# A change to a kernel

A Trainium2 kernel in raw Bass. Each change is traced through the code before it is run; then its result is given, and at the end why.

## The inputs

From the reference program:

~~~python
D_MODEL = 1024
BATCH = 1
SEQ = 256
DEPTH = 2
CTX_LEN = 256
GRID_W = 64
FOURIER_WIDTH = D_MODEL // 4
FOURIER_GROUPS = 4
FOURIER_GROUP_DIM = FOURIER_WIDTH // FOURIER_GROUPS
POOL_WINDOWS = (2, 4, 8, 16)
POOL_WIDTH = D_MODEL // 4
POOL_GROUP_DIM = POOL_WIDTH // len(POOL_WINDOWS)
HEAD_DIM = 64
Q_WIDTH = D_MODEL // 2
N_HEADS = Q_WIDTH // HEAD_DIM
N_KV_HEADS = N_HEADS // 4
GQA_GROUP = N_HEADS // N_KV_HEADS
KV_WIDTH = N_KV_HEADS * HEAD_DIM
ROPE_THETA = 10000.0
ROPE_AX_FREQS = HEAD_DIM // 4
Q_BLOCK = 128
N_BRANCHES = 3
OFF_P = FOURIER_WIDTH
OFF_Q = OFF_P + POOL_WIDTH
OFF_K = OFF_Q + Q_WIDTH
OFF_V = OFF_K + KV_WIDTH
OFF_G = OFF_V + KV_WIDTH
IN_COLS = OFF_G + N_BRANCHES * D_MODEL
PEER_HEADS = 8
PEER_KEYS = 128
PEER_EXPERTS = PEER_KEYS * PEER_KEYS
PEER_TOPK = 16
PEER_KEY_DIM = 128
PEER_QDIM = 2 * PEER_KEY_DIM
PEER_CHUNK = 128
EPS = 1e-6
MIX_WIDTH = 2 * D_MODEL
BLOCK = 128
SWA_HEADS = (MIX_WIDTH // 4) // HEAD_DIM
SWA_WINDOW = 128
def setup_inputs(seed=0):
    out = dict(first_inputs(seed))
    for name, value in second_inputs(seed + 1).items():
        if name != "x":
            out[name + "_2"] = value
    return out
def setup_inputs(seed=0):
    import zlib
    import numpy as np
    out = dict(_drawn_inputs(seed))
    spreads = {}
    factors = {'ctx': 2.732,
     'norm_mix': 4.743,
     'pool_scale': 6.209,
     'q_norm': 8.0,
     'k_norm': 8.0,
     'norm_ffn': 3.415,
     'swa_sinks_2': 8.0,
     'ssm_norm_w_2': 3.658,
     'norm_xq_w_2': 8.0,
     'norm_mem_w_2': 8.0}
    for name, (base, spread) in spreads.items():
        noise = np.random.default_rng([zlib.crc32(name.encode()), seed]).standard_normal(out[name].shape)
        drawn = base * np.exp(spread * noise) if base else spread * noise
        out[name] = jnp.asarray(drawn.astype(out[name].dtype))
    for name, factor in factors.items():
        out[name] = (out[name] * factor).astype(out[name].dtype)
    return out
~~~

## The kernel

This version passes the check below. Parts that the changes do not touch are left out, as marked.

~~~python
from contextlib import ExitStack
from itertools import islice
import numpy as np
import concourse.bass as bass
from concourse import mybir
from concourse.alu_op_type import AluOpType as ALU
ACT = mybir.ActivationFunctionType
F32 = mybir.dt.float32
U32 = mybir.dt.uint32
I32 = mybir.dt.int32
AX = mybir.AxisListType.X
P = 128
DM = 1024
KD = DM // P
# ... lines 15 to 39 left out
class Signal:
    def __init__(self, nc, name):
        self.sem = nc.alloc_semaphore(name)
        self.total = 0
        self.base = 0
        self.watch = None
    def one(self, by=1):
        self.total += by
        return self.sem, by
    def at(self, n):
        if self.watch:
            self.watch(n)
        return self.sem, self.base + n
# ... lines 53 to 72 left out
    ch = np.arange(64)
# ... lines 74 to 77 left out
    inv = (10000.0 ** (-np.arange(16, dtype=np.float32) / 16)).astype(np.float32)
# ... lines 79 to 86 left out
    inv = (1.0 / (10000.0 ** (np.arange(0, 64, 2, dtype=np.float32) / 64))).astype(np.float32)
# ... lines 88 to 90 left out
def build_kernel(nc, io, out):
# ... lines 92 to 96 left out
    turned = area("turned", KD * 512)
# ... lines 98 to 116 left out
    soft = area("soft", 512)
    psum = nc.alloc_psum_tensor("psum", [P, 8, 512], F32)
    ident, ones, iota16 = common[:, 0:128], common[:, 128:256], common[:, 256:272]
    def signal(name):
        return Signal(nc, name)
    products = signal("products")
    read_v, read_a = signal("read_v"), signal("read_a")
    step_v, step_a = signal("step_v"), signal("step_a")
    ready_v, ready_a, ready_g = signal("ready_v"), signal("ready_a"), signal("ready_g")
    filled, emptied = signal("filled"), signal("emptied")
    gated, scaled = signal("gated"), signal("scaled")
# ... lines 128 to 144 left out
    def open_stage():
        for s in every:
            s.base = s.total
    def chain(eng, step, ins):
        ins.then_inc(*step.one())
        eng.wait_ge(*step.now())
# ... lines 151 to 173 left out
        for b, (c0, c1) in enumerate(((0, 512), (512, 1024), (1024, 1280))):
# ... lines 175 to 203 left out
        c0, n = 512 * W2_END, W2_TOKEN_COLS - 512 * W2_END
# ... lines 205 to 207 left out
        for half in range(2):
# ... lines 209 to 315 left out
    def hosted():
        return host[0] and host[0].block
# ... lines 318 to 329 left out
    def run_stage(tensor=None, vector=None, scalar=None, sync=None):
# ... lines 331 to 449 left out
        def vector(dve):
            dve.memset(columns, 0.0).then_inc(*step_v.one())
            dve.wait_ge(*step_v.now())
            for a, rows in enumerate(heights):
                dve.wait_ge(*products.at(a + 1))
                c0 = a * P if a < 2 else 2 * P
                chain(dve, step_v, dve.tensor_copy(columns[:, c0:c0 + rows], psum[:, a, 0:rows]))
            for name in ("conv_w_2", "conv_b_2"):
                c0, n = where[name]
                chain(dve, step_v, dve.tensor_scalar(columns[:, c0:c0 + n], columns[:, c0:c0 + n], HALVED, None, ALU.mult))
# ... lines 460 to 535 left out
        c0 = where["ada_b"][0] + 48 * l
# ... lines 537 to 545 left out
        rows = soft[0:2, 0:512]
# ... lines 547 to 745 left out
        before = read_a.now()
        def tensor(pe):
            if hosted():
                pe.wait_ge(*before)
            for i in range(len(gate_list)):
                if i % 4 == 0:
                    yield 0
                pe.wait_ge(*ready_v.at(i + 1))
                pe.matmul(psum[:, i // 4, 128 * (i % 4):128 * (i % 4) + 128], ones, diag[i % 3],
                          start=True, stop=True).then_inc(*products.one())
        def vector(dve):
            for i, (w, s, k) in enumerate(gate_list):
                if i >= 3:
                    dve.wait_ge(*products.at(i - 2))
                dve.tensor_scalar(diag[i % 3], ident, mods_v[:, 8 * (2 + 3 * w) + k, s:s + 1], None, ALU.mult).then_inc(*ready_v.one())
        def scalar(act):
            for q in range(len(gate_list) // 4):
                act.wait_ge(*products.at(4 * q + 4))
                w, s, k = gate_list[4 * q]
                act.copy(gate_row(w, s)[:, P * k:P * k + 512], psum[:, q, :]).then_inc(*read_a.one())
# ... lines 766 to 771 left out
        def vector(dve):
            dve.wait_ge(sums.summed.sem, ADA_BLOCKS - ADA_FIRST)
            chain(dve, step_v, dve.tensor_tensor(
                out=mods_v[:, 16:48, :], in0=psum[:, 6, 32:96].rearrange("p (j s) -> p j s", s=2),
                in1=ada_bias(0, 16, 48, 2), op=ALU.add))
            gates(dve)
            make_gain(dve, 0, 1, 2)
# ... lines 779 to 788 left out
        chain(dve, step_v, dve.tensor_tensor(out=mods_v[:, j0:j1, 0:1], in0=raw[:, j0:j1, 0:1],
                                             in1=ada_bias(1, j0, j1, 1), op=ALU.add))
    def rest_of_second(sums, j0, j1, count):
        open_stage()
        def vector(dve):
            add_rest_of_second(dve, sums, j0, j1, count)
            make_gain(dve, 1, 1, 1)
        run_stage(vector=vector)
# ... lines 797 to 802 left out
        def vector(dve):
            for j0, j1, ns in ((0, 16, 2), (16, 24, 1)):
                chain(dve, step_v, dve.tensor_copy(mods_v[:, j0:j1, 0:ns], second_mods[:, j0:j1, 0:ns]))
            gates(dve)
            make_gain(dve, 1, 0, 2)
# ... lines 808 to 824 left out
    def norm_stage(tiles, gain, shift, place=None, sync=None):
        open_stage()
        n, nb = len(tiles), banks()
        def scalar(act):
            for i, t in enumerate(tiles):
                act.activation(mixed_v[:, t, :], stream[:, t, :], ACT.Square,
                               accum_out=stats[:, t:t + 1]).then_inc(*ready_a.one())
            for g in range(2 * n) if hosted() else range(1, 2 * n, 2):
                yield g + 1
                act.wait_ge(*products.at(g + 1))
                for q in range(4):
                    k, t = 4 * (g % 2) + q, tiles[g // 2]
                    ins = act.activation(turned_s[t // 2 if place is None else place][:, k, (t % 2) * P:(t % 2) * P + P], psum[:, g % nb, q * P:q * P + P], ACT.Identity,
                                         scale=gain(k, t), bias=shift(k, t) if shift else 0.0)
                ins.then_inc(*read_a.one())
        def vector(dve):
            for i0 in range(0, n, 2):
                t = tiles[i0]
                yield 5.0
                dve.wait_ge(*ready_a.at(i0 + 2))
                inverse_root(dve, stats[:, 16 + t:18 + t], stats[:, t:t + 2], stats[:, 32:38], DM)
                for t in tiles[i0:i0 + 2]:
                    dve.tensor_scalar(mixed_v[:, t, :], stream[:, t, :], stats[:, 16 + t:17 + t], None,
                                      ALU.mult).then_inc(*ready_v.one())
# ... lines 849 to 858 left out
        def tensor(pe):
            for g in range(2 * n):
                t = tiles[g // 2]
                yield g + 1
                pe.wait_ge(*ready_v.at(g // 2 + 1))
                if g >= nb:
                    pe.wait_ge(*(read_v if g % 2 == 0 else read_a).at((g - nb) // 2 + 1))
                for q in range(4):
                    k = 4 * (g % 2) + q
                    mm = pe.transpose(psum[:, g % nb, q * P:q * P + P], mixed_v[:, t, k * P:k * P + P], ident)
                mm.then_inc(*products.one())
# ... lines 870 to 873 left out
        def tensor(pe):
            for g, (sources, _) in enumerate(groups):
                yield g + 1
                if g >= nb and hosted():
                    pe.wait_ge(*read_a.at(g - nb + 1))
                elif g >= nb:
                    pe.wait_ge(*(read_v if g % 2 == 0 else read_a).at((g - nb) // 2 + 1))
                for q, src in enumerate(sources):
                    mm = pe.transpose(psum[:, g % nb, q * P:q * P + P], src, ident)
                mm.then_inc(*products.one())
# ... lines 884 to 898 left out
        def scalar(act):
            for g in range(len(groups)) if hosted() else range(1, len(groups), 2):
                yield g + 1
                act.wait_ge(*products.at(g + 1))
                for c0, w, dst, scale in groups[g][1]:
                    src = psum[:, g % nb, c0:c0 + w]
                    if len(dst.shape) == 3:
                        src = src.rearrange("p (a b) -> p a b", a=dst.shape[1])
                    ins = act.activation(dst, src, ACT.Copy, scale=scale)
                ins.then_inc(*read_a.one())
        run_stage(tensor, vector, scalar, sync)
    class RawTurn:
# ... lines 911 to 914 left out
        def tensor(self, pe):
            for i, (half, t) in enumerate(self.groups):
                for q in range(4):
                    k = 4 * half + q
                    mm = pe.transpose(psum[:, i, q * P:q * P + P], stream[:, t, k * P:k * P + P], ident)
                mm.then_inc(*products.one())
        def await_half(self, pe, half):
# ... lines 922 to 928 left out
        def vector(self, dve):
            for i, (half, t) in enumerate(self.groups[:-1]):
                dve.wait_ge(*products.at(i + 1))
                for q in range(4):
                    k = 4 * half + q
                    ins = dve.tensor_scalar(self.home[:, k, t * P:t * P + P], psum[:, i, q * P:q * P + P],
                                            self.gain(k, t), None, ALU.mult)
                ins.then_inc(*read_v.one())
            dve.wait_ge(*ready_a.at(2))
        def scalar(self, act):
            if len(self.tiles) > 1:
                self.squares(act)
            i, (half, t) = self.count - 1, self.groups[-1]
            act.wait_ge(*products.at(i + 1))
            for q in range(4):
                k = 4 * half + q
                ins = act.activation(self.home[:, k, t * P:t * P + P], psum[:, i, q * P:q * P + P], ACT.Copy, scale=self.gain(k, t))
            ins.then_inc(*read_a.one())
            if len(self.tiles) == 1:
                self.squares(act)
        def squares(self, act):
            for t in range(2):
                act.activation(mixed_v[:, t, :], stream[:, t, :], ACT.Square,
                               accum_out=stats[:, t:t + 1]).then_inc(*ready_a.one())
# ... lines 953 to 955 left out
    def roots_ahead(copies=()):
        def vector(dve):
            inverse_root(dve, roots, stats[:, 0:2], stats[:, 32:38], DM)
            for t in range(2):
                dve.tensor_scalar(roots_diag[:, t, :], ident, roots[:, t:t + 1], None, ALU.mult).then_inc(*ready_v.one())
            dve.wait_ge(*filled.at(1))
            chain(dve, emptied, dve.tensor_copy(roots_row, psum[:, 7, 0:256]))
        def scalar(act):
            act.wait_ge(*ready_v.at(2))
            for dst, src, t in copies:
                act.activation(dst, src, ACT.Copy, scale=roots[:, t:t + 1])
        def tensor(pe):
            pe.wait_ge(*ready_v.at(2))
            for t in range(2):
                mm = pe.matmul(psum[:, 7, t * P:t * P + P], ones, roots_diag[:, t, :], start=True, stop=True)
            mm.then_inc(*filled.one())
        return vector, scalar, tensor
    def linear_stage(jobs, beside=None, sync=None, ahead=None, turn=None):
# ... lines 974 to 976 left out
        for job in jobs:
            keys, kind, items, lhs, dst = job
# ... lines 979 to 981 left out
        order = {"v": turn.count - 1 if turn else 0, "a": 1 if turn else 0}
# ... lines 983 to 989 left out
        def product(g):
            return products.at((turn.count if turn else 0) + after(g) + 1)
        def tensor(pe):
# ... lines 993 to 995 left out
            for job in jobs:
                keys, kind, items, lhs, dst = job
# ... lines 998 to 1008 left out
                for j, w in enumerate(weights):
                    pe.wait_ge(*landing[len(used)])
                    for q, it in enumerate(items):
# ... lines 1012 to 1015 left out
                        if ahead and len(ahead) > 2 and b == 7:
                            pe.wait_ge(*emptied.at(1))
# ... lines 1018 to 1039 left out
        def vector(dve):
# ... lines 1041 to 1047 left out
            for g, (job, it, e) in enumerate(groups):
# ... lines 1049 to 1052 left out
                dve.wait_ge(*product(g))
# ... lines 1054 to 1068 left out
                else:
                    d = dst(it)
                    scale = 1.0
                    if isinstance(d, tuple):
                        d, scale = d
                    if job[1] == "scaled":
                        dve.scalar_tensor_tensor(out=d, in0=psum[:, g % nb, 0:256], scalar=scale, in1=roots_row,
                                                 op0=ALU.mult, op1=ALU.mult).then_inc(*read_v.one())
                        continue
                    dve.tensor_scalar(d, psum[:, g % nb, 0:d.shape[1]], scale, None, ALU.mult).then_inc(*read_v.one())
        def scalar(act):
# ... lines 1080 to 1084 left out
            for g, (job, it, e) in enumerate(groups):
                if e != "a":
                    continue
# ... lines 1088 to 1090 left out
                act.wait_ge(*product(g))
                d = job[4](it)
                scale = 1.0
                if isinstance(d, tuple):
                    d, scale = d
                act.activation(d, psum[:, g % nb, 0:d.shape[1]], ACT.Copy, scale=scale).then_inc(*read_a.one())
            for _ in others:
                pass
        run_stage(tensor, vector, scalar, sync)
# ... lines 1100 to 1103 left out
    sims_area = proj[:, 3072:7168]
    row_slots = ([lent[:, DM * u:DM * u + DM] for u in range(4)]
                 + [turned[:, DM * u:DM * u + DM] for u in range(2)]
# ... lines 1107 to 1110 left out
    four_t, pool_t, attn_t = ([v[:, c0:c1, :] for v in lifted_s] for c0, c1 in ((0, 2), (2, 4), (4, 8)))
# ... lines 1112 to 1114 left out
    def branch_stage(l, s):
        open_stage()
        units = range(2)
        turned_f = mixed[:, 2048 * s:2048 * s + 1024].rearrange("p (u n) -> p u n", u=2)
        pooled = mixed[:, 2048 * s + 1024:2048 * s + 1536].rearrange("p (u n) -> p u n", u=2)
        def tensor(pe):
            for u, ch in enumerate(units):
                yield 2 * u + 1
                for i, table in enumerate((c_len, s_len)):
                    for k in range(2):
# ... lines 1125 to 1133 stand in the diff
                mm.then_inc(*products.one())
            for u, ch in enumerate(units):
                yield 2 * len(units) + 2 * u + 1
                pe.wait_ge(*read_v.at(u + 1))
                pe.matmul(psum[:, 2 * u, 0:256], c_ch, turned_f[:, u, 0:256], start=True, stop=False)
                pe.matmul(psum[:, 2 * u, 0:256], s_ch, turned_f[:, u, 256:512], start=False, stop=True).then_inc(*products.one())
                pe.wait_ge(*read_a.at(u + 1))
                pe.matmul(psum[:, 2 * u + 1, 0:256], pool_blocks[:, (2 * l + ch) * P:(2 * l + ch + 1) * P], pooled[:, u, :],
                          start=True, stop=True).then_inc(*products.one())
        def vector(dve):
            for u in range(len(units)):
                yield 4.0
                dve.wait_ge(*products.at(2 * u + 1))
                dve.tensor_copy(turned_f[:, u, :], psum[:, 2 * u, :]).then_inc(*read_v.one())
            for u, ch in enumerate(units):
                yield 4.0
                dve.wait_ge(*products.at(2 * len(units) + 2 * u + 1))
                dve.tensor_copy(four_t[s][:, ch, :], psum[:, 2 * u, 0:256]).then_inc(*read_v.one())
        def scalar(act):
            for u in range(len(units)):
                yield 2 * u + 2
                act.wait_ge(*products.at(2 * u + 2))
                act.copy(pooled[:, u, :], psum[:, 2 * u + 1, 0:256]).then_inc(*read_a.one())
            for u, ch in enumerate(units):
                yield 2 * len(units) + 2 * u + 2
                act.wait_ge(*products.at(2 * len(units) + 2 * u + 2))
                act.activation(pool_t[s][:, ch, :], psum[:, 2 * u + 1, 0:256], ACT.Copy,
                               scale=column("pool_scale", 2 * l + ch)).then_inc(*read_a.one())
        run_stage(tensor, vector, scalar)
    def rotated(t):
        return sims_area[:, 2816 + 640 * (t % 2):3456 + 640 * (t % 2)]
    def rotate_stage(*args):
        open_stage()
        run_stage(vector=rotate_work(*args))
    def rotate_work(l, tiles, base, cos, sin, axes, gains):
        f = HD // (2 * axes)
        work = ([sims_area[:, 1536 + 640 * i:2176 + 640 * i] for i in range(2)] if gains else
# ... lines 1171 to 1173 left out
        def halves(v):
            return v.rearrange("p (h c d) -> p h c d", h=2, d=HD)
        def vector(dve):
            for t in tiles:
# ... lines 1178 to 1183 left out
                if gains:
                    a = work[0].rearrange("p (h d) -> p h d", d=HD)[:, h0:10, :]
                    chain(dve, step_v, dve.tensor_tensor(out=a, in0=xh, in1=xh, op=ALU.mult))
                    chain(dve, step_v, dve.tensor_reduce(stats[:, h0:10], a, AX, ALU.add))
# ... lines 1188 to 1191 left out
                    if h0 == 0:
                        q = x[:, 0:512]
                        chain(dve, step_v, dve.tensor_tensor(
                            out=q.rearrange("p (h d) -> p h d", d=HD) if t < 2 else paired(dst[:, 0:512]),
                            in0=q.rearrange("p (h d) -> p h d", d=HD) if t < 2 else halves(q),
# ... lines 1197 to 1202 left out
                if t < 2:
                    a, b = work[0], work[1]
                    c, s = cos[:, t, :], sin[:, t, :]
                    chain(dve, step_v, dve.tensor_tensor(out=a.rearrange("p (h d) -> p h d", d=HD), in0=xh,
                                                         in1=c.unsqueeze(1).broadcast_to([P, 10, HD]), op=ALU.mult))
                    xv = x.rearrange("p (h a b f) -> p h a b f", h=10, a=axes, b=2)
                    bv = b.rearrange("p (h a b f) -> p h a b f", h=10, a=axes, b=2)
                    sv = s.rearrange("p (a b f) -> p a b f", a=axes, b=2)
                    for side in range(2):
                        chain(dve, step_v, dve.tensor_tensor(
                            out=bv[:, :, :, side, :], in0=xv[:, :, :, 1 - side, :],
                            in1=sv[:, :, side, :].unsqueeze(1).broadcast_to([P, 10, axes, f]), op=ALU.mult))
                    chain(dve, step_v, dve.tensor_tensor(out=paired(dst[:, 0:512]), in0=halves(a[:, 0:512]),
                                                         in1=halves(b[:, 0:512]), op=ALU.add))
# ... lines 1217 to 1222 stand in the diff
        n = len(units)
        pieces = sum(len(tiles) for _, tiles, _, _ in filler) * KD
        def due(i):
            return pieces * min(i + 1, n) // n
        def fill(pe):
            g = 0
            for key, tiles, lhs, _ in filler:
                w = take(pe, key)
                for t in tiles:
                    if g >= 2:
                        pe.wait_ge(*emptied.at(g - 1))
# ... lines 1234 to 1242 left out
        def empty(act):
            g = 0
            for key, tiles, _, store in filler:
                for t in tiles:
                    act.wait_ge(*filled.at(g + 1))
                    store(act, t, psum[:, 6 + g % 2, :]).then_inc(*emptied.one())
                    g += 1
                    yield
        s_buf, p_buf, t_buf = ([temps[:, w * i:w * i + w] for i in range(i0, i0 + m)]
                               for i0, m, w in ((0, 2, wide), (2, 3, wide), (5, 2, wide)))
# ... lines 1253 to 1260 left out
        def product(j, mk):
            return psum[mk["p0"]:mk["p0"] + mk["np"], deep + 2 + j % 2, mk["c0"]:mk["c0"] + mk["w"]]
        def maxima(i):
            return 1 if i == 0 else 2 * i
        def divided(i):
            return 2 * i + 3 if i < n - 1 else 2 * n
        def tensor(pe):
            filling, done = fill(pe), 0
            for i in range(n + 3):
                if i < n:
                    u = units[i]
                    yield nth_product(i, 0)
                    if i >= deep:
                        pe.wait_ge(*ready_a.at(i - deep + 1))
                    for j, (a, b) in enumerate(u["scores"]):
# ... lines 1276 to 1280 left out
                if 0 <= i - 2 < n:
                    j = i - 2
                    yield nth_product(j, 1)
                    if hosted():
                        pe.wait_ge(*scaled.at(j + 1))
                    else:
                        pe.wait_ge(*ready_v.at(divided(j)))
# ... lines 1288 to 1292 left out
                if i >= 3:
# ... lines 1294 to 1296 left out
                    if j >= 2:
                        pe.wait_ge(*(emptied if hosted() else read_v).at(j - 1))
                    kt = units[j]["keys"] // P
                    for mk in units[j]["outputs"]:
                        o = product(j, mk)
                        for k in range(kt):
                            probs, v = t_buf[j % 2][:, k * P:k * P + P], mk["values"](k)
# ... lines 1304 to 1306 left out
        def vector(dve):
            for i in range(n + 4):
                if i < n:
                    u = units[i]
                    keys = u["keys"]
# ... lines 1312 to 1316 left out
                    if u.get("mask") is not None:
                        dst = s_buf[i % 2][:, 0:keys]
                        if i >= 2:
                            dve.wait_ge(*ready_a.at(i - 1))
# ... lines 1321 to 1326 left out
                    neg = soft[:, 4 * (i % 3):4 * (i % 3) + 1]
                    if u.get("sink") is None:
                        dve.tensor_reduce(neg, src, AX, ALU.max, negate=True).then_inc(*ready_v.one())
                    else:
                        chain(dve, step_v, dve.tensor_reduce(neg, src, AX, ALU.max))
                        dve.tensor_scalar(neg, neg, u["sink"], -1.0, ALU.max, ALU.mult).then_inc(*ready_v.one())
                if 1 <= i <= n:
                    j = i - 1
                    keys = units[j]["keys"]
                    total, extra, inv = (soft[:, 4 * (j % 3) + q:4 * (j % 3) + q + 1] for q in (1, 2, 3))
                    dve.wait_ge(*ready_a.at(j + 1))
                    if units[j].get("sink") is not None:
                        chain(dve, step_v, dve.tensor_tensor(out=total, in0=total, in1=extra, op=ALU.add))
                    if hosted():
                        dve.reciprocal(inv, total).then_inc(*ready_v.one())
                        continue
                    chain(dve, step_v, dve.reciprocal(inv, total))
                    dve.tensor_scalar(p_buf[j % 3][:, 0:keys], p_buf[j % 3][:, 0:keys], inv, None,
                                      ALU.mult).then_inc(*ready_v.one())
# ... lines 1346 to 1349 left out
                        ins = dve.tensor_copy(mk["dst"], product(j, mk))
                    ins.then_inc(*read_v.one())
        def scalar(act):
            emptying, done = empty(act), 0
            for i in range(n + 4 if hosted() else n + 2):
# ... lines 1355 to 1357 left out
                if i < n:
                    u = units[i]
                    keys = u["keys"]
                    yield nth_product(i, 0)
                    act.wait_ge(*ready_v.at(maxima(i)))
                    if i >= 3:
                        act.wait_ge(*products.at(nth_product(i - 3, 1)))
                    neg, total, extra = (soft[:, 4 * (i % 3) + q:4 * (i % 3) + q + 1] for q in range(3))
                    if u.get("sink") is not None:
                        act.activation(extra, u["sink"], ACT.Exp, bias=neg).then_inc(*step_a.one())
                    src = psum[:, i % deep, 0:keys] if u.get("mask") is None else s_buf[i % 2][:, 0:keys]
                    act.activation(p_buf[i % 3][:, 0:keys], src, ACT.Exp, bias=neg, accum_out=total).then_inc(*ready_a.one())
                if hosted() and 1 <= i <= n:
                    j = i - 1
                    probs = p_buf[j % 3][:, 0:units[j]["keys"]]
                    act.wait_ge(*ready_v.at(divided(j)))
                    act.activation(probs, probs, ACT.Copy, scale=soft[:, 4 * (j % 3) + 3:4 * (j % 3) + 4]).then_inc(*scaled.one())
                if 2 <= i < n + 2:
                    j = i - 2
                    keys = units[j]["keys"]
# ... lines 1378 to 1381 left out
                    act.copy(t_buf[j % 2][:, 0:keys], psum[:, deep + j % 2, 0:keys]).then_inc(*read_a.one())
                if hosted() and i >= 4:
# ... lines 1384 to 1388 left out
                    ins.then_inc(*emptied.one())
        run_stage(tensor, vector, scalar, sync)
    def merge_stage(l, s, part="all", place=None, beside=None):
# ... lines 1392 to 1399 left out
        units, gate_at, branch_at = [], [], []
# ... lines 1401 to 1435 left out
        def scalar(act):
            for q, ((_, _, gates, _), _) in enumerate(units):
                if not gates:
                    continue
                yield gate_at[q]
                act.wait_ge(*products.at(gate_at[q]))
                if q >= 2:
                    act.wait_ge(*read_v.at(q - 1))
                act.activation(tanh[q % 2], psum[:, 2 * (q % deep), :], ACT.Tanh, scale=0.5).then_inc(*read_a.one())
# ... lines 1445 to 1592 left out
    def sixteen(dve, searches):
        last = [None] * len(searches)
        for part in range(5):
            for i, (values, indices, src) in enumerate(searches):
                if last[i]:
                    dve.wait_ge(*last[i])
                span = slice(0, 8) if part < 3 else slice(8, 16)
# ... lines 1600 to 1609 left out
        both = search_area(t, l)[:, 0:2 * CANDIDATES].rearrange("p (i n) -> p i n", i=2)
# ... lines 1611 to 1643 left out
        chain(dve, step_v, dve.tensor_tensor(out=first, in0=first, in1=scratch_u, op=ALU.max))
        chain(dve, step_v, dve.tensor_scalar(rough, first, 4.0, None, ALU.mult))
        chain(dve, step_v, dve.scalar_tensor_tensor(out=rough, in0=first, scalar=12.0, in1=rough, op0=ALU.add, op1=ALU.min))
        chain(dve, step_v, dve.scalar_tensor_tensor(out=second, in0=rough, scalar=-4.0, in1=pos, op0=ALU.mult, op1=ALU.add))
    def pair_indices(dve, t, h):
# ... lines 1649 to 1664 left out
        for i in range(2):
            dve.wait_ge(*last[i])
            eq4 = hot[i].rearrange("p (h j r) -> p h j r", h=2, r=16)
            keys = best_i[:, 2 * h:2 * h + 4, :].rearrange("p (h s) k -> p h s k", s=2)[:, :, i, :]
# ... lines 1669 to 1672 left out
    def write_picks(dve, l, t, c0=0, c1=PICKS, written=picked):
        number = spare[:, 2 * TOPK:4 * TOPK] if c1 == 2 * TOPK else side_f[:, c0:c1]
        chain(dve, step_v, dve.scalar_tensor_tensor(out=number, in0=gathered_i[0][:, c0:c1], scalar=128.0,
                                                    in1=gathered_i[1][:, c0:c1], op0=ALU.mult, op1=ALU.add))
# ... lines 1677 to 1681 left out
        def vector(dve):
            pair_indices(dve, t, PEER_HEADS - 2)
            dve.wait_ge(*step_v.now())
            write_picks(dve, l, t, 2 * TOPK, PICKS)
            after(dve)
        run_stage(vector=vector)
# ... lines 1688 to 1690 left out
        run_stage(vector=vector, scalar=scalar)
    def softmax_work(t):
# ... lines 1693 to 1704 left out
        def scalar(act):
            yield None
            act.wait_ge(*ready_v.at(1))
            act.activation(probs_g[:, t, :], top, ACT.Exp).then_inc(*ready_a.one())
        return vector, scalar
    def topk_stage(l, t, beside=None):
# ... lines 1711 to 1715 left out
        def scalar(act):
            if others:
                yield from others(act)
            yield from softmax_scalar(act)
        def step(dve, ins):
            chain(dve, step_v, ins)
        def vector(dve):
# ... lines 1723 to 1732 left out
            for side in range(2):
# ... lines 1734 to 1738 left out
                keys = best_i.rearrange("p (h s) k -> p h s k", s=2)[:, :, side, :]
# ... lines 1740 to 1771 left out
    class RowWork:
# ... lines 1773 to 1814 left out
        def vector_row(self, dve):
# ... lines 1816 to 1831 left out
            if which == 0:
                dve.scalar_tensor_tensor(out=src, in0=src, scalar=1.0, in1=kept_row, op0=ALU.mult, op1=ALU.mult,
                                         accum_out=weight).then_inc(rows_used.sem, 1)
# ... lines 1835 to 1847 left out
        def scalar_rows(self, act, stop):
            while self.row_act < stop:
# ... lines 1850 to 1864 left out
                act.activation(diags[n % DIAGS], ident, ACT.Copy, scale=dots[:, j:j + 1]).then_inc(diag_ready.sem, 1)
# ... lines 1866 to 1887 left out
        def answer(self, act, c0, c1, nth):
            arg, power = (v[:, c0:c1] for v in self.scratch[1:3])
            act.wait_ge(asked.sem, nth)
            act.activation(power, arg, ACT.Exp).then_inc(*answered.one())
        def weigh(self, dve, t, c0, c1, nth):
            power, low, part = (v[:, c0:c1] for v in self.scratch[2:5])
            dots_, probs = dots[:, c0:c1], probs_g[:, t, c0:c1]
# ... lines 1895 to 1924 left out
    def experts_stage(s, gelu_row, guests, sync=None, follows=None):
# ... lines 1926 to 1949 left out
        with nc.Block(no_gpsimd_drain=follows is not None) as block:
# ... lines 1951 to 1966 left out
            def _(sp):
                issue_loads(sp)
                if stored.total:
                    sp.wait_ge(*stored.now())
        rows_used.total += PICKS * 4
        gathers_done[0] += 1
        begun[0] = until_kept
    def turn_heads(s, tiles):
        q_t, k_t = heads[:, 2048:3072].rearrange("p (c t) -> p c t", c=4), heads[:, 3072:3584]
        groups = []
        for t in tiles:
            j = t - 2 * s
            src = rotated(t) if j < 2 else mixed_v[:, t, 0:640]
            if j < 2:
                groups.append(([src[:, c * P:c * P + P] for c in range(4)],
                               [(0, 512, q_t[:, :, j * P:j * P + P], HD ** -0.5)]))
            groups.append(([src[:, 512:640]], [(0, 128, k_t[:, j * P:j * P + P], 1.0)]))
        turn_stage(groups)
    def first_attention(s, sync=None):
        q_t, k_t = heads[:, 2048:3072].rearrange("p (c t) -> p c t", c=4), heads[:, 3072:3584]
        tiles = (2 * s, 2 * s + 1)
        key_tiles = [0, 1, 2, 3] if s == 0 else [2, 3]
        def values(k, half):
# ... lines 1990 to 2007 stand in the diff
        def base(t):
            if s == 0 and t >= 2:
                return context_kv[:, t - 2, 0:128]
            return proj1[:, t % 2, 512:1152]
        return base
    def input_norm(l, tiles, place=None, sync=None):
        norm_stage(tiles, lambda k, t: first_gain(0, k, t // 2), lambda k, t: first_shift(0, k, t // 2), place, sync)
    def project(l, s, with_context, place, sync=None):
        tiles = [2 * s, 2 * s + 1]
        def lhs(k, t):
# ... lines 2018 to 2022 left out
        linear_stage([([("w_in", l, b)], "rows", tiles + [2, 3] if b == 2 and with_context else tiles, lhs,
# ... lines 2024 to 2035 left out
    def mix_early(l):
        def last_of_tables():
            branch_stage(l, 0)
            tables_read.append(products.now())
# ... lines 2040 to 2042 left out
    def mix_late(l):
        return [lambda: input_norm(l, [2, 3]),
                lambda: linear_stage([([("w_in_kv", l)], "rows", [2, 3], normed, lambda t: context_kv[:, t - 2, :])]),
                lambda: rotate_stage(l, [2, 3], attention_base(0), cos1, sin1, 2, True),
                lambda: turn_heads(0, [2, 3]), lambda: first_attention(0, load_second), lambda: merge_stage(l, 0, "late")]
    def to_keys(l, s):
        tiles = [2 * s, 2 * s + 1]
        return [lambda: turn_mixed(s, HALVED),
                lambda: linear_stage([([("w_out", l, b)], "rows", tiles, normed, ("add", lambda t: gate_row(0, s), 512 * b))
# ... lines 2052 to 2054 left out
    def first_block():
# ... lines 2056 to 2068 left out
        turn, out_, norm, back, keys = to_keys(0, 0)
# ... lines 2070 to 2074 left out
        sums.host(keys, 2.0, then_rows=lambda pool: rows_beside_keys(pool, wq0, 4))
# ... lines 2076 to 2081 left out
        wide, slim = (1.2, 0.45), (0.4, 0.4)
# ... lines 2083 to 2094 left out
        turn, out_, norm, back, keys = to_keys(1, 0)
# ... lines 2096 to 2101 left out
        sums.host(keys, 3.4, then_rows=lambda pool: rows_beside_keys(pool, wq0_, 6))
# ... lines 2103 to 2143 left out
    def memory_root():
        def vector(dve):
            dve.wait_ge(*ready_a.at(2))
            inverse_root(dve, stats[:, 18:20], stats[:, 2:4], stats[:, 32:38], DM)
            for t in (2, 3):
                dve.tensor_scalar(mixed_v[:, t, :], stream[:, t, :], stats[:, 16 + t:17 + t], None, ALU.mult).then_inc(*ready_v.one())
        def scalar(act):
            act.wait_ge(*loaded.now())
            for t in (2, 3):
                act.activation(mixed_v[:, t, :], stream[:, t, :], ACT.Square,
                               accum_out=stats[:, t:t + 1]).then_inc(*ready_a.one())
# ... lines 2155 to 2161 left out
    def gain_memory_pair(act, l, g, bank):
        act.wait_ge(*filled.at(g + 1))
        for i in range(2):
            k = 2 * g + i
            ins = act.activation(turned_s[1][:, k, :], psum[:, bank, 256 * i:256 * i + 256], ACT.Copy,
                                 scale=column("norm_mem_w_2", 8 * l + k))
        ins.then_inc(*emptied.one())
    def key_rows(l, scratch, m0):
        rows = scratch.rearrange("p (t n) -> p t n", t=2)
        k_t = memory_k[l].rearrange("p (c t) -> p c t", c=8)
# ... lines 2172 to 2188 left out
        def scalar(act):
            for n in range(4):
# ... lines 2191 to 2193 left out
                act.copy(rows[:, t, 512 * b:512 * b + 512], psum[:, n, :]).then_inc(*read_a.one())
# ... lines 2195 to 2202 left out
        before = read_a.now()
        open_stage()
        tensor_rows, scalar = key_rows(l, gate_rows[:, 0:2048], 1)
        def tensor(pe):
            pe.wait_ge(*before)
            yield from tensor_rows(pe)
        def vector(dve):
            for n in range(8):
                yield 3.5, n + 1
# ... lines 2212 to 2216 left out
    def keys_beside_search(l):
        values_done = read_a.now()
        tensor_rows, scalar_rows = key_rows(l, mixed[:, 2048:4096], 2)
        def tensor(pe):
            yield 1
            pe.wait_ge(*values_done)
            for g in range(4):
                turn_memory_pair(pe, g, g)
            pe.wait_ge(*emptied.at(4))
            yield from tensor_rows(pe)
        def scalar(act):
            yield 1
            for g in range(4):
                gain_memory_pair(act, l, g, g)
            yield from scalar_rows(act)
        return tensor, scalar
    def second_ahead():
# ... lines 2234 to 2238 left out
        def tensor(pe):
# ... lines 2240 to 2247 left out
            for j, b in enumerate(W2_AHEAD):
# ... lines 2249 to 2251 left out
                if j == 0:
                    pe.wait_ge(*emptied.at(2))
# ... lines 2254 to 2256 left out
        def vector(dve):
            yield 3.0, 1
            for j in range(2):
                yield 6.9, 2 + j
        def scalar(act):
            yield 1
            for half in range(2):
                act.wait_ge(*filled.at(half + 1))
# ... lines 2265 to 2267 left out
                ins.then_inc(*emptied.one())
            for j in range(2):
                yield 2 + j
                act.wait_ge(*products.at(j + 1))
                act.copy(mixed_v[:, 3, 512 * j:512 * j + 512], psum[:, 2 + j, :]).then_inc(*read_a.one())
# ... lines 2273 to 2282 left out
    def small_work(l):
# ... lines 2284 to 2291 left out
        def vector(dve, banks, products_before):
            def step(ins):
                chain(dve, step_v, ins)
            dve.wait_ge(*ready_a.at(1))
# ... lines 2296 to 2345 left out
        def scalar(act):
            act.activation(a_row, a_log[l], ACT.Exp).then_inc(*ready_a.one())
            act.wait_ge(*ready_v.at(1))
            act.activation(e, e, ACT.Exp).then_inc(*ready_a.one())
            yield
            for c in range(12):
                act.wait_ge(*ready_v.at(2 + c + 1))
                if c >= 4:
                    act.wait_ge(*read_v.at(c - 3))
                act.activation(tanh[c % 4], conv[:, c, :], ACT.Tanh).then_inc(*ready_a.one())
                yield
        def tensor(pe, banks):
            pe.wait_ge(*ready_v.at(2))
            for bank, src, n in ((banks[0], z[:, :, 0:8], 8), (banks[1], decays, 16)):
                for t in range(2):
                    for k in range(2):
                        pe.matmul(psum[:, bank, n * t:n * t + n], upper[:, k, t * P:t * P + P], src[:, k, :],
                                  start=k == 0, stop=k == 1)
            for bank, src, n in ((banks[0], softened[:, :, 0:8], 8), (banks[1], decays, 16)):
                for k in range(2):
                    mm = pe.matmul(psum[0:n, bank, 256:512], src[:, k, :], upper[:, k, :], start=k == 0, stop=k == 1)
            mm.then_inc(*products.one())
# ... lines 2368 to 2372 left out
    def second_attention(l):
# ... lines 2374 to 2378 left out
        for t in range(2):
            span = slice(t * P, t * P + P)
# ... lines 2381 to 2401 left out
        units = []
        for t in range(2):
            seen = P * (t + 1)
            for half in range(2):
                for c in range(4):
                    rows = slice(64 * half, 64 * half + 64)
# ... lines 2408 to 2429 left out
        temps = turned[:, 2048:3840] if l else turned[:, 0:1792]
# ... lines 2431 to 2442 left out
        order = [(0, 0), (0, 1), (1, 0), (1, 1), (0, 2), (1, 2), (0, 3), (1, 3)]
# ... lines 2444 to 2644 left out
        q_t = lifted[:, 2048:4096].rearrange("p (c t) -> p c t", c=8)
        k_t = (heads[:, 0:2048] if l == 0 else memory_k[1]).rearrange("p (c t) -> p c t", c=8)
# ... lines 2647 to 2659 left out
        units = []
# ... lines 2661 to 2680 left out
        def scalar(act):
            for t in range(2):
                act.activation(mixed_v[:, t, :], stream[:, t, :], ACT.Square,
                               accum_out=stats[:, t:t + 1]).then_inc(*ready_a.one())
        def vector(dve):
            dve.wait_ge(*ready_a.at(2))
            inverse_root(dve, stats[:, 16:18], stats[:, 0:2], stats[:, 32:38], DM)
            dve.wait_ge(*loaded.at(16))
            for t in range(2):
                dve.scalar_tensor_tensor(out=mixed_v[:, t, :], in0=stream[:, t, :], scalar=stats[:, 16 + t:17 + t],
                                         in1=gain, op0=ALU.mult, op1=ALU.mult).then_inc(*ready_v.one())
        run_stage(vector=vector, scalar=scalar, sync=sync)
# ... lines 2693 to 2720 left out
~~~

## The check

Each version is built for the chip and then run in the instruction-level simulator with its race detector on. The run must end, and the outputs must be finite and agree with the reference within bounds. A version can fail by a data race, a semaphore race, a deadlock, NaN or inf, wrong values, a read of memory that it has not written, or a refusal by the build. The simulator fills memory that was never written with NaN and refuses most reads of bytes that still belong to an earlier tile.

## Change 1, to the kernel above

~~~diff
--- before.py
+++ after.py
@@ -1125,9 +1125,9 @@
                         mm = pe.matmul(psum[:, 2 * u, 256 * i:256 * i + 256], proj1[:, k, ch * P:ch * P + P],
                                        table[:, k, :], start=k == 0, stop=k == 1)
                 mm.then_inc(*products.one())
-                for half in range(2):
-                    g = 2 * ch + half
-                    for k in range(2):
+                for k in range(2):
+                    for half in range(2):
+                        g = 2 * ch + half
                         mm = pe.matmul(psum[64 * half:64 * half + 64, 2 * u + 1, 0:256],
                                        proj1[:, k, 256 + 64 * g:320 + 64 * g], pools[:, g, k, :],
                                        start=k == 0, stop=k == 1)
@@ -1217,6 +1217,117 @@
                     chain(dve, step_v, dve.tensor_tensor(out=dst[:, 512:640], in0=a[:, 512:640], in1=b[:, 512:640],
                                                          op=ALU.add))
         return vector
+    def pair_attention(pairs, temps, wide, sync=None):
+        open_stage()
+        n = len(pairs)
+        p_buf, t_buf = ([temps[:, wide * i:wide * i + wide] for i in range(i0, i0 + 4)] for i0 in (0, 4))
+        order = {}
+        for r in range(n + 2):
+            if r < n:
+                order.update({("scores", 2 * r + half): len(order) + 1 + half for half in range(2)})
+            if 1 <= r <= n:
+                order.update({("turned", 2 * r - 2 + half): len(order) + 1 + half for half in range(2)})
+            if r >= 2:
+                order["out", r - 2] = len(order) + 1
+        def product(j):
+            return psum[:, 5, P * (j % 2):P * (j % 2) + P]
+        def maximum(u):
+            return 4 * (u // 2) + u % 2 + 1
+        def divided(u):
+            return 4 * (u // 2) + u % 2 + 3
+        def tensor(pe):
+            for r in range(n + 2):
+                if r < n:
+                    p = pairs[r]
+                    keys = p["keys"]
+                    yield order["scores", 2 * r]
+                    if r:
+                        pe.wait_ge(*ready_a.at(2 * r - 1))
+                    for c0 in (0, keys // 2):
+                        for half, (a, b) in enumerate(p["scores"]):
+                            mm = pe.matmul(psum[:, (2 * r + half) % 3, c0:c0 + keys // 2], a, b[:, c0:c0 + keys // 2], start=True, stop=True)
+                            if c0:
+                                mm.then_inc(*products.one())
+                if 1 <= r <= n:
+                    for u in (2 * r - 2, 2 * r - 1):
+                        yield order["turned", u]
+                        if hosted():
+                            pe.wait_ge(*scaled.at(u + 1))
+                        else:
+                            pe.wait_ge(*ready_v.at(divided(u)))
+                        if u >= 2:
+                            pe.wait_ge(*read_a.at(u - 1))
+                        for k in range(pairs[r - 1]["keys"] // P):
+                            mm = pe.transpose(psum[:, 3 + u % 2, k * P:k * P + P], p_buf[u % 4][:, k * P:k * P + P], ident)
+                        mm.then_inc(*products.one())
+                if r >= 2:
+                    j = r - 2
+                    yield order["out", j]
+                    pe.wait_ge(*read_a.at(2 * j + 2))
+                    if j >= 2:
+                        pe.wait_ge(*(emptied if hosted() else read_v).at(j - 1))
+                    kt = pairs[j]["keys"] // P
+                    for k in range(kt):
+                        for half in range(2):
+                            mm = pe.matmul(product(j)[64 * half:64 * half + 64, :], pairs[j]["values"](k, half),
+                                           t_buf[(2 * j + half) % 4][:, k * P:k * P + P], start=k == 0, stop=k == kt - 1)
+                    mm.then_inc(*products.one())
+        def statistics(u):
+            return (soft[:, 4 * (u % 4) + q:4 * (u % 4) + q + 1] for q in range(3))
+        def vector(dve):
+            for r in range(n + 3):
+                if 1 <= r <= n:
+                    for u in (2 * r - 2, 2 * r - 1):
+                        neg, total, inv = statistics(u)
+                        probs = p_buf[u % 4][:, 0:pairs[r - 1]["keys"]]
+                        dve.wait_ge(*ready_a.at(u + 1))
+                        if hosted():
+                            dve.reciprocal(inv, total).then_inc(*ready_v.one())
+                            continue
+                        chain(dve, step_v, dve.reciprocal(inv, total))
+                        dve.tensor_scalar(probs, probs, inv, None, ALU.mult).then_inc(*ready_v.one())
+                if r < n:
+                    for u in (2 * r, 2 * r + 1):
+                        neg, total, inv = statistics(u)
+                        yield 2.0
+                        dve.wait_ge(*products.at(order["scores", u]))
+                        if u >= 4 and hosted():
+                            dve.wait_ge(*scaled.at(u - 3))
+                        dve.tensor_reduce(neg, psum[:, u % 3, 0:pairs[r]["keys"]], AX, ALU.max, negate=True).then_inc(*ready_v.one())
+                if r >= 3 and not hosted():
+                    dve.wait_ge(*products.at(order["out", r - 3]))
+                    dve.tensor_copy(pairs[r - 3]["dst"], product(r - 3)).then_inc(*read_v.one())
+        def scalar(act):
+            for r in range(n + 3):
+                if hosted() and 1 <= r <= n:
+                    for u in (2 * r - 2, 2 * r - 1):
+                        neg, total, inv = statistics(u)
+                        probs = p_buf[u % 4][:, 0:pairs[r - 1]["keys"]]
+                        act.wait_ge(*ready_v.at(divided(u)))
+                        act.activation(probs, probs, ACT.Copy, scale=inv).then_inc(*scaled.one())
+                if r < n:
+                    for u in (2 * r, 2 * r + 1):
+                        neg, total, inv = statistics(u)
+                        keys = pairs[r]["keys"]
+                        yield order["scores", u]
+                        act.wait_ge(*ready_v.at(maximum(u)))
+                        if u >= 4:
+                            act.wait_ge(*products.at(order["turned", u - 4]))
+                        act.activation(p_buf[u % 4][:, 0:keys], psum[:, u % 3, 0:keys], ACT.Exp, bias=neg,
+                                       accum_out=total).then_inc(*ready_a.one())
+                if 1 <= r <= n:
+                    for u in (2 * r - 2, 2 * r - 1):
+                        keys = pairs[r - 1]["keys"]
+                        yield order["turned", u]
+                        act.wait_ge(*products.at(order["turned", u]))
+                        if u >= 4:
+                            act.wait_ge(*products.at(order["out", u // 2 - 2]))
+                        act.copy(t_buf[u % 4][:, 0:keys], psum[:, 3 + u % 2, 0:keys]).then_inc(*read_a.one())
+                if r >= 3 and hosted():
+                    yield order["out", r - 3]
+                    act.wait_ge(*products.at(order["out", r - 3]))
+                    act.copy(pairs[r - 3]["dst"], product(r - 3)).then_inc(*emptied.one())
+        run_stage(tensor, vector, scalar, sync)
     def attention_stage(units, temps, wide, filler=(), sync=None):
         open_stage()
         deep = 2 if host[0] or filler else 3
@@ -1990,18 +2101,15 @@
             if k < 2:
                 return proj1[:, k, 1152 + 64 * half:1216 + 64 * half]
             return context_kv[:, k - 2, 128 + 64 * half:192 + 64 * half]
-        units = []
+        wide = P * len(key_tiles)
+        pairs = []
         for t in tiles:
-            for half in range(2):
-                for c in range(4):
-                    rows = slice(64 * half, 64 * half + 64)
-                    span = slice((t % 2) * P, (t % 2) * P + P)
-                    units.append(dict(
-                        keys=P * len(key_tiles), scores=[(q_t[rows, c, span], k_t[rows, 0:P * len(key_tiles)])],
-                        outputs=[dict(values=lambda k, half=half: values(k, half), p0=64 * half, np=64, c0=0, w=128,
-                                      turned=True, dst=attn_t[s][rows, c, span])]))
-        wide = P * len(key_tiles)
-        attention_stage(units, sims_area[:, 0:7 * wide], wide, sync=sync)
+            for c in range(4):
+                span = slice((t % 2) * P, (t % 2) * P + P)
+                halves = [slice(64 * half, 64 * half + 64) for half in range(2)]
+                pairs.append(dict(keys=wide, scores=[(q_t[rows, c, span], k_t[rows, 0:wide]) for rows in halves],
+                                  values=values, dst=attn_t[s][:, c, span]))
+        pair_attention(pairs, sims_area[:, 0:8 * wide], wide, sync)
     cos1 = tables[:, 3328:3456].rearrange("p (t d) -> p t d", t=2)
     sin1 = tables[:, 3456:3584].rearrange("p (t d) -> p t d", t=2)
     def attention_base(s):
~~~

### Trace

1. The hunks.
- `branch_stage.tensor`: the pooling loops swap to `k` outer, `half` inner. They write bank `2*u+1`, partitions 0:64 and 64:128, columns 0:256.
- New `pair_attention`: scores in banks `u % 3`, transposes in banks `3 + u % 2`, products in bank 5 at columns `P*(j%2)`. `p_buf` and `t_buf` have 4 slots each, and statistics sit at `soft[:, 4*(u%4)+q]`. Signals: `products`, `ready_v`, `ready_a`, `read_a`, `read_v`, `step_v`, `scaled`, `emptied`.
- `first_attention`: 16 units become 8 pairs (n = 8), `wide` is 512 for s = 0 and 256 for s = 1, and temps grow from `7*wide` to `8*wide`.

2. Does the swapped pooling order break accumulation? The order is now (k0,h0 start), (k0,h1 start), (k1,h0), (k1,h1). The Trainium skill page "PSUM — Partial Sum Buffer" states that a first matmul clears bits only over its bank and the quadrants it writes. Half 0 writes quadrants 0–1 and half 1 writes quadrants 2–3, so the second start leaves half 0's bits set. The `out` matmuls split the same way with `product(j)[64*half:...]`, and both accumulate correctly.

3. Space. `sims_area = proj[:, 3072:7168]` is 4096 columns, and `8*512 = 4096` fits exactly. The range covers `rotated(t)`, which the earlier `turn_heads` stage consumes; the old 3584 columns already reached `rotated(0)`. `soft` is used up to column 14 of 512.

4. Counts of `products`. Round 0: scores0 = 1, scores1 = 2. Round 1: scores2 = 3, scores3 = 4, turned0 = 5, turned1 = 6. Round 2: scores4 = 7, scores5 = 8, turned2 = 9, turned3 = 10, out0 = 11. `len(order)` stays fixed while each comprehension builds. In `tensor`, `if c0:` increments on the second column half only, once per `half`, giving two increments per round. The table matches the PE stream.

5. The real order of `ready_v` increments, from `vector`. In each round the `1 <= r <= n` block (divide units 2r-2, 2r-1) comes before the `r < n` block (maxima of 2r, 2r+1).
- r = 0: max0 = 1, max1 = 2.
- r = 1: div0 = 3, div1 = 4, max2 = 5, max3 = 6.
- r = 2: div2 = 7, div3 = 8, max4 = 9, max5 = 10.
- r = 7: div12 = 27, div13 = 28, max14 = 29, max15 = 30.
- r = 8: div14 = 31, div15 = 32.

`maximum(u) = 4*(u//2)+u%2+1` gives 1, 2, 5, 6, 9 and 30 for u = 15. `divided(u)` gives 3, 4, 7, 8 and 32 for u = 15. Both formulas agree with the stream.

6. Are score banks rewritten under a reader? Round r writes banks `2r % 3` and `(2r+1) % 3` after `pe.wait_ge(*ready_a.at(2*r-1))`, which is the Exp of unit 2r-2.
- r = 1 writes banks 2 and 0. Bank 0 held unit 0, and the wait is ready_a 1. Unit 1 stays in bank 1, untouched.
- r = 2 writes banks 1 and 2, held by units 1 and 2, and the wait is 3.
- r = 7 writes units 14 and 15 over units 11 and 12, and the wait is 13.

The DVE reduce of the old unit precedes its Exp through `ready_v.at(maximum(u))`, so DVE and ACT never share a score bank. The two row halves of one round go to different banks. Bank 0 is written by unit 0 (rows 0:64) and then unit 3 (rows 64:128), with the ready_a wait between them.

7. Transpose banks and `t_buf`. Unit u's transpose waits `read_a.at(u-1)`, the copy of unit u-2 out of the same bank. ACT's copy into `t_buf[u%4]` waits `order["out", u//2-2]`, the pair that last read that slot (u = 4 waits out0 = 11). `out` j waits `read_a.at(2*j+2)`, which covers both its copies. The Exp into `p_buf[u%4]` waits `order["turned", u-4]`. These buffers are ordered.

8. Statistics slots. The DVE write of `neg` for u = 4 follows its wait on ready_a 4 in the same round, so Exp 0 has read the slot. ACT's `accum_out=total` for u = 4 waits on max4, which the DVE issued after reciprocal 0. The unhosted `inv` rewrite for u = 4 waits ready_a 5, behind turned0, behind div0. In hosted mode `scaled.at(u-3)` guards it. These close.

9. Deadlock? PE round 2: scores wait ready_a 3, turned2 waits ready_v 7 and read_a 1, out0 waits read_a 2. ACT round 1 does Exp2 and Exp3, then copies 0 and 1. DVE round 2 needs ready_a 3 and 4, then products 7 and 8. ACT round 2's copies wait turned2 = 9 and turned3 = 10. ACT round 3's copy of unit 4 waits out0 = 11, issued in PE round 2. Every wait points to earlier work, so there is no cycle.

10. Bank 5. `product(j)` alternates columns 0:128 and 128:256 of the same bank on all 128 partitions. The old `product` alternated banks, `deep + 2 + j % 2`. The only guard on the write is `if j >= 2: pe.wait_ge(*(emptied if hosted() else read_v).at(j-1))`, the copy of pair j-2. Is the copy of pair j-1 ordered against the write of pair j by another path?
- Unhosted: DVE copies product 0 at the end of its round 3, after `products.at(11)`. PE writes out1 in its round 3, after turned5 (ready_v `divided(5)` = 12, DVE round 3, before the maxima and the copy) and `read_a.at(6-2)` = 4. With j = 1 there is no `read_v` wait. DVE's copy follows max6 and max7, which need only scores of PE round 3. Nothing makes out1 wait for the copy. Nothing makes the copy wait for out1 either.
- Hosted: ACT copies product 0 at the end of its round 3. Out1 needs `read_a` 4 (ACT round 2), `scaled` 6 (start of ACT round 3) and, through turned5, `read_a` 4. ACT's round 3 copy of unit 5 waits turned5, and the product copy comes right after it, waiting only 11. PE issues out1 straight after turned5, so the two run side by side.
- Last trip: out7 waits for the copy of pair 5 only, and the copy of pair 6 waits for out6 only.

The same skill page says that a different address in the same bank and quadrant still collides, and that guards go by bank and quadrant.

11. Remaining places. The `yield` handling in `run_stage` is left out and is not relied upon. Transposes write PSUM from SBUF, and each matmul stays within 256 columns. The `dst` of `attn_t[s][:, c, span]` takes both halves on the partitions the old units used.

12. Weighing. Counts, flags, space and the other buffers close. The fault is in step 10: a PE write into one column half of bank 5 is unordered with the DVE or ACT read of the other half, from pair 1 onward in both modes. The missing order does not depend on the schedule. No deadlock or refusal precedes it. The forecast is a PSUM bank conflict reported as a data race, with a residual chance that the detector tracks only bytes here.

Verdict before the run: it fails with a data race (chance of passing: 22 in 100).

### Result

The version failed with a data race.

~~~text
PsumBankConflict: PSUM bank conflict (core 0): PE WRITE(psum) and the earlier DVE READ(psum) both use PSUM bank 5, partitions 0-31, and nothing orders them: the earlier instruction is DVE instruction #232 and engine PE is only synchronized with DVE instructions through #228.
Prior Instruction I-1569 : DVE TensorCopy wait:S[products]>=64 out=[dt.float32@lifted_set+1024:[[4096, 128], [1, 128]]] in=[dt.float32@psum_set+2560:[[4096, 128], [1, 128]]]  update:S[read_v]++1
Current Instruction I-1709 :  PE Matmult wait:S[read_a]>=31 out=[dt.float32@psum_set+2688:[[4096, 64], [1, 128]]] in=[dt.float32@proj_set+6144:[[9216, 128], [1, 128]], dt.float32@proj_set+1152:[[9216, 128], [1, 64]]] start_tensor_calc=True stop_tensor_calc=False tile_size=(128, 64) tile_position=(0, 0) 
  Fi
~~~

## Trying a fix

Step 10: the message pairs the DVE TensorCopy from column 2560 (even pair, waiting products>=64) with the PE Matmult to 2688 (odd pair, waiting read_a>=31), both bank 5; its tail is cut. Each `out` must await the preceding pair's copy; hosting leaves no printed spare bank.

~~~diff
--- before.py
+++ after.py
@@ -1265,6 +1265,6 @@
                     yield order["out", j]
                     pe.wait_ge(*read_a.at(2 * j + 2))
-                    if j >= 2:
-                        pe.wait_ge(*(emptied if hosted() else read_v).at(j - 1))
+                    if j >= 1:
+                        pe.wait_ge(*(emptied if hosted() else read_v).at(j))
                     kt = pairs[j]["keys"] // P
                     for k in range(kt):
~~~

Count j means the copies of pairs 0 to j-1 are done, so no reader remains in bank 5. In round 3 the copy of pair 0 needs only out0, the round 3 scores and, hosted, turned 4 and 5, all issued before out1; the last pair follows suit, so no cycle appears. The left-out `run_stage` interleaving and a bank handed over between hosted stages remain as risks. Chance of passing: 84 in 100.

The patched version passed the check.

The run confirms that waiting for the preceding copy lets the kernel pass; the patched version was not run on a chip. The wait cures the fault and gives up any overlap of `out` j with the copy of pair j-1. The cause's "no printed spare bank" rests on left-out lines. The forecast's "needs only" is too narrow: unhosted, the copy of pair 0 also follows the divides behind `ready_a` 5 and 6, earlier work too.

## Why change 1 failed

The rule that decides the case is the one of the Trainium skill page "PSUM — Partial Sum Buffer": two engines may not touch one bank and quadrant unordered, even at disjoint columns. Before the change, `attention_stage` alternated banks, `deep + 2 + j % 2`, so waiting for the copy of j-2 was enough. A chip would likely be harmed whenever the two accesses overlap: that page reports an error status and wrong reads (not run).

The trace in hindsight. The trace's forecast was right, and step 10 decided it: the missing wait for j = 1, `read_a` 4 and `divided(5)` = 12 recount correctly. Step 9 leaves out that ACT round 3's copy of unit 4 first waits turned4 = 14, which is also earlier work, so the finding of no cycle stands. The message settles the doubt in step 12: the detector tracks banks, not bytes alone. The hosted conflict of step 10 went unreported; the same `emptied` wait removes it in the patched version. The `yield` handling in `run_stage` stayed unseen, as step 11 said.

To carry over. When a change packs a double-buffered PSUM output into two column halves of one bank on the same quadrants, a wait carried over from a two-bank rotation (reader of j-2) no longer suffices. Check that the PE write of slot j is ordered against the DVE or ACT read of slot j-1.
